# A change to a kernel

A Trainium2 kernel in Tile for eight cores. Each change is traced through the code before it is run; then its result is given, and at the end why.

## The inputs

From the reference program:

~~~python
D_MODEL = 2048
BATCH = 1
SEQ = 512
DEPTH = 1
BRANCH_W = D_MODEL // 2
HEAD_DIM = 128
N_HEADS_A = BRANCH_W // HEAD_DIM
DH_A = HEAD_DIM // 2
DV_A = HEAD_DIM
N_HEADS_B = BRANCH_W // HEAD_DIM
N_KV_B = N_HEADS_B // 4
GROUP_B = N_HEADS_B // N_KV_B
DH_B = HEAD_DIM
ROPE_THETA = 10000.0
GRID_W = 64
Q_BLOCK = 128
EPS = 1e-6
COL_SIZES = (
    N_HEADS_A * 2 * DH_A,
    N_HEADS_A * 2 * DH_A,
    N_HEADS_A * DV_A,
    BRANCH_W,
    N_HEADS_B * DH_B,
    N_KV_B * DH_B,
    N_KV_B * DH_B,
    BRANCH_W,
    D_MODEL,
    D_MODEL,
)
COL_TOTAL = int(sum(COL_SIZES))
SPLIT_POINTS = tuple(int(c) for c in np.cumsum(COL_SIZES)[:-1])
kernel_name = "hybrid_gated_diffattn_axialgqa_block"
_drawn_inputs = setup_float32
def setup_float32(seed: int = 0) -> dict:
    key = jax.random.key(0)
    ks = jax.random.split(key, 16)
    f32 = jnp.float32
    x = jax.random.normal(ks[0], (BATCH, SEQ, D_MODEL), f32)
    norm_g = 1.0 + 0.01 * jax.random.normal(ks[1], (DEPTH, D_MODEL), f32)
    w_in = jax.random.normal(ks[2], (DEPTH, D_MODEL, COL_TOTAL), f32) * D_MODEL ** -0.5
    lambda_q1 = 0.1 * jax.random.normal(ks[3], (DEPTH, DH_A), f32)
    lambda_k1 = 0.1 * jax.random.normal(ks[4], (DEPTH, DH_A), f32)
    lambda_q2 = 0.1 * jax.random.normal(ks[5], (DEPTH, DH_A), f32)
    lambda_k2 = 0.1 * jax.random.normal(ks[6], (DEPTH, DH_A), f32)
    subln_g = 1.0 + 0.01 * jax.random.normal(ks[7], (DEPTH, DV_A), f32)
    q_norm_g = 1.0 + 0.01 * jax.random.normal(ks[8], (DEPTH, DH_B), f32)
    k_norm_g = 1.0 + 0.01 * jax.random.normal(ks[9], (DEPTH, DH_B), f32)
    w_out_a = jax.random.normal(ks[10], (DEPTH, BRANCH_W, D_MODEL), f32) * BRANCH_W ** -0.5
    w_out_b = jax.random.normal(ks[11], (DEPTH, BRANCH_W, D_MODEL), f32) * BRANCH_W ** -0.5
    w_o = jax.random.normal(ks[12], (DEPTH, D_MODEL, D_MODEL), f32) * D_MODEL ** -0.5
    final_g = 1.0 + 0.01 * jax.random.normal(ks[13], (D_MODEL,), f32)
    return {"x": x, "norm_g": norm_g, "w_in": w_in,
            "lambda_q1": lambda_q1, "lambda_k1": lambda_k1,
            "lambda_q2": lambda_q2, "lambda_k2": lambda_k2,
            "subln_g": subln_g, "q_norm_g": q_norm_g, "k_norm_g": k_norm_g,
            "w_out_a": w_out_a, "w_out_b": w_out_b, "w_o": w_o, "final_g": final_g}
def setup_float32(seed=0):
    import zlib
    import numpy as np
    out = dict(_drawn_inputs(seed))
    spreads = {}
    factors = {'norm_g': 8.0,
     'lambda_q1': 8.0,
     'lambda_k1': 5.961,
     'lambda_q2': 8.0,
     'lambda_k2': 2.728,
     'subln_g': 8.0,
     'q_norm_g': 8.0,
     'k_norm_g': 8.0,
     'final_g': 5.551}
    for name, (base, spread) in spreads.items():
        noise = np.random.default_rng([zlib.crc32(name.encode()), seed]).standard_normal(out[name].shape)
        drawn = base * np.exp(spread * noise) if base else spread * noise
        out[name] = __import__('jax').numpy.asarray(drawn.astype(out[name].dtype))
    for name, factor in factors.items():
        out[name] = (out[name] * factor).astype(out[name].dtype)
    return out
def setup_inputs():
    return {k: jnp.asarray(v).astype(jnp.bfloat16) for k, v in setup_float32(0).items()}
~~~

## The kernel

This version passes the check below.

~~~python
import numpy as np
from concourse import mybir
import concourse.bass as bass
from concourse.masks import make_identity
BF = mybir.dt.bfloat16
F16 = mybir.dt.float16
F32 = mybir.dt.float32
I32 = mybir.dt.int32
AF = mybir.ActivationFunctionType
OP = mybir.AluOpType
AX = mybir.AxisListType
EPS = 1e-6
GROUPS = [list(range(8))]
def input_shard_spec():
    return {}
def _tables():
    inv = 1.0 / (10000.0 ** (np.arange(0, 64, 2, dtype=np.float32) / np.float32(64)))
    s = np.arange(512, dtype=np.float32)
    angs = [s[:, None] * inv, np.floor(s / 64)[:, None] * inv, (s % 64)[:, None] * inv]
    cos = np.concatenate([np.concatenate([np.cos(a), np.cos(a)], 1) for a in angs], 1)
    sin = np.concatenate([np.concatenate([-np.sin(a), np.sin(a)], 1) for a in angs], 1)
    both = np.stack([cos, sin], 1).reshape(4, 128, 2, 192).transpose(1, 2, 0, 3)
    return np.ascontiguousarray(both.reshape(128, 2 * 4 * 192)).astype(np.float16)
def _kv_tables():
    full = _tables().reshape(128, 2, 4, 192)
    out = np.zeros((8, 128, 514), np.float16)
    for r in range(8):
        if r < 4:
            half = full[:, :, :, 64 + 64 * (r % 2):128 + 64 * (r % 2)]
            out[r, :, 512] = 1
        else:
            half = np.zeros((128, 2, 4, 64), np.float16)
            half[:, 0] = 1
            out[r, :, 513] = 1
        out[r, :, :512] = half.reshape(128, 512)
    return out
def kernel(tc, ins, outs):
    nc = tc.nc
    x, w = ins["x"], ins["w_in"]
    tab = nc.inline_tensor(_tables(), name="ropetab")
    kvtab = nc.inline_tensor(_kv_tables(), name="kvtab")
    out = outs[0]
    pid_sp = nc.sync.partition_id()
    o128 = nc.sync.snap(pid_sp * 128)
    o64 = nc.sync.snap(pid_sp * 64)
    o256 = nc.sync.snap(pid_sp * 256)
    ohalf = nc.sync.snap((pid_sp % 2) * 64)
    g2p = nc.gpsimd.snap((nc.gpsimd.partition_id() // 4) * 2)
    with (
        tc.sbuf_pool(name="sb", bufs=1) as sb,
        tc.psum_pool(name="ps", bufs=1) as ps,
        tc.manual_schedule(
            engines={mybir.EngineType.PE, mybir.EngineType.DVE, mybir.EngineType.Activation}
        ),
    ):
        def t(shape, dt, name, bufs=None, tag=None):
            kw = {}
            if bufs:
                kw = dict(bufs=bufs, tag=tag or name)
            return sb.tile(shape, dt, name=name, **kw)
        def acc(name, tag="f"):
            return ps.tile([128, 512], F32, name=name, tag=tag, bufs=2)
        def po(name, shape=(128, 512)):
            return ps.tile(list(shape), F32, name=name, tag="o", bufs=2)
        turn = [0]
        def bank(name):
            turn[0] += 1
            return ps.tile([128, 512], F32, name=name, tag=("tp", "kv")[turn[0] % 2], bufs=1)
        def rsqrt_steps(dst, src, n, scale, tagp):
            v = t([128, n], F32, tagp + "_v")
            h = t([128, n], F32, tagp + "_h")
            y = t([128, n], F32, tagp + "_y")
            q = t([128, n], F32, tagp + "_q")
            nc.vector.tensor_scalar(v[:], src, scale, EPS, op0=OP.mult, op1=OP.add)
            yield
            nc.vector.tensor_scalar(
                y[:].bitcast(I32), v[:].bitcast(I32), 1, None, op0=OP.logical_shift_right
            )
            nc.vector.tensor_scalar(h[:], v[:], -0.5, None, op0=OP.mult)
            yield
            nc.vector.tensor_scalar(
                y[:].bitcast(I32), y[:].bitcast(I32), -1.0, float(0x5F3759DF),
                op0=OP.mult, op1=OP.add,
            )
            for it in range(2):
                yield
                nc.vector.tensor_tensor(q[:], y[:], y[:], op=OP.mult)
                yield
                nc.vector.tensor_tensor(q[:], q[:], h[:], op=OP.mult)
                yield
                nc.vector.scalar_tensor_tensor(
                    dst if it == 1 else y[:], q[:], 1.5, y[:], op0=OP.add, op1=OP.mult
                )
        def rsqrt(*args):
            for _ in rsqrt_steps(*args):
                pass
        xt = t([128, 4, 2048], BF, "xt", bufs=1, tag="xm")
        gn16 = t([16, 128], BF, "gn16")
        w1 = t([128, 16, 4, 128], BF, "w1", bufs=1, tag="w1")
        wkv = t([128, 16, 64], BF, "wkv")
        wz = t([128, 16, 2, 128], BF, "wz", bufs=1, tag="wz")
        wg = t([128, 16, 2, 256], BF, "wg")
        rt = t([128, 2, 4, 192], F16, "rt", bufs=1, tag="rt")
        lam4 = t([128, 4, 64], BF, "lam4")
        gq = t([128, 128], BF, "gq")
        gk = t([128, 64], BF, "gk")
        kt = t([128, 514], F16, "kt")
        gs = t([128, 128], BF, "gs")
        gf = t([128, 256], BF, "gf")
        xr = x[0].rearrange("(s p) d -> p s d", p=128)
        wr = w[0].rearrange("(k p) c -> p k c", p=128)
        def load_x(c):
            nc.sync.dma_start(
                out=xt[:, :, c * 256:(c + 1) * 256], in_=xr[:, :, c * 256:(c + 1) * 256]
            )
        def load_gate(j, base, kk, n):
            ks = slice(n * kk, n * kk + n)
            nc.sync.dma_start(out=wg[:, ks, j, :], in_=wr[:, ks, bass.ds(o256 + base, 256)])
        def load_w1(k, n):
            ks = slice(k, k + n)
            for j, base in enumerate((4096, 0, 1024, 2048)):
                nc.sync.dma_start(
                    out=w1[:, ks, j, :], in_=wr[:, ks, bass.ds(o128 + base, 128)]
                )
        load_x(0)
        nc.scalar.dma_start(out=gn16[:], in_=ins["norm_g"][0].rearrange("(k p) -> k p", p=128))
        load_x(1)
        for c in range(8):
            ks = slice(2 * c, 2 * c + 4)
            if c % 2 == 0:
                load_gate(0, 6656, c // 2, 4)
            load_w1(2 * c, 2)
            if c % 2 == 0:
                nc.sync.dma_start(out=wkv[:, ks, :], in_=wr[:, ks, bass.ds(o64 + 5120, 64)])
            if c < 6:
                load_x(c + 2)
            if c == 5:
                nc.sync.dma_start(out=kt[:], in_=kvtab[bass.ds(pid_sp, 1), :, :].rearrange("r p c -> (r p) c"))
                nc.sync.dma_start(
                    out=gk[:], in_=ins["k_norm_g"][0, bass.ds(ohalf, 64)].partition_broadcast(128)
                )
        def load_small():
            nc.scalar.dma_start(out=rt[:], in_=tab[:, :].rearrange("p (a s c) -> p a s c", a=2, s=4))
            for tl, n in ((gq, "q_norm_g"), (gs, "subln_g")):
                nc.scalar.dma_start(out=tl[:], in_=ins[n][0].partition_broadcast(128))
            for j, n in enumerate(("lambda_q1", "lambda_k1", "lambda_q2", "lambda_k2")):
                nc.scalar.dma_start(out=lam4[:, j, :], in_=ins[n][0].partition_broadcast(128))
        for kk in range(2):
            for j, base in enumerate((3072, 5632)):
                ks = slice(8 * kk, 8 * kk + 8)
                nc.sync.dma_start(
                    out=wz[:, ks, j, :], in_=wr[:, ks, bass.ds(o128 + base, 128)]
                )
        idb = t([128, 128], BF, "idb")
        idh = t([128, 128], F16, "idh")
        onesh = t([128, 128], F16, "onesh")
        epst = t([128, 1], F32, "epst")
        nc.vector.memset(epst[:], EPS)
        warm = t([128, 512], BF, "warm", bufs=1, tag="junk")
        nc.vector.memset(warm[:], 0.0)
        wp = bank("wp")
        for i in range(8):
            nc.tensor.matmul(wp[:], warm[:, 0:128], warm[:], start=True, stop=True)
        make_identity(nc, idb[:])
        nc.vector.tensor_copy(idh[:], idb[:])
        nc.vector.memset(onesh[:], 1.0)
        xpb = [
            b[:].bitcast(BF).rearrange("p (h s c) -> p h s c", h=2, s=4)[:, 0]
            for b in (bank("xpb0"), po("xpb1"))
        ]
        nc.tensor.transpose(xpb[1][:, 0, 0:16], gn16[:], idb[0:16, 0:16])
        gT = t([128, 16], F32, "gT")
        nc.vector.tensor_copy(gT[:], xpb[1][:, 0, 0:16])
        xT = t([128, 16, 512], F16, "xT")
        qkv = [acc(f"qkv{s}", "sf"[s % 2]) for s in range(4)]
        kvp = bank("kvp")
        gpa = po("gpa")
        junk = t([128, 512], BF, "junk", bufs=1, tag="junk")
        ss = t([128, 4, 4], F32, "ss")
        def xpose(k):
            for s in range(4):
                nc.tensor.transpose(xpb[k % 2][:, s, :], xt[:, s, k * 128:(k + 1) * 128], idb[:])
            src = xpb[k % 2].rearrange("p a b -> p (a b)")
            nc.vector.tensor_scalar(xT[:, k, :], src, gT[:, k:k + 1], None, op0=OP.mult)
        def squares(h):
            for s in range(4):
                nc.scalar.activation(
                    junk[:], xt[:, s, h * 512:(h + 1) * 512], AF.Square, accum_out=ss[:, s, h:h + 1]
                )
        def proj_gate(k):
            nc.tensor.matmul(
                gpa[:], wg[:, k, 0, 0:128], xT[:, k, :], start=(k == 0), stop=(k == 15)
            )
        def proj_kv(k, s):
            nc.tensor.matmul(
                kvp[:, s * 64:(s + 1) * 64], xT[:, k, s * 128:(s + 1) * 128], wkv[:, k, :],
                start=(k == 0 and s == 0), stop=(k == 15), skip_group_check=True,
            )
        def proj(k, s):
            nc.tensor.matmul(
                qkv[s][:], xT[:, k, s * 128:(s + 1) * 128], w1[:, k].rearrange("p a b -> p (a b)"),
                start=(k == 0), stop=(k == 15),
            )
        TAIL = 12
        for h in range(4):
            squares(h)
            if h == 1:
                load_small()
        for k in range(4):
            xpose(k)
        done = 4
        for k in range(TAIL):
            proj_gate(k)
            for s in range(4):
                proj(k, s)
                if s == 1 and k == 10:
                    xpose(done)
                    done += 1
            for s in range(4):
                proj_kv(k, s)
            if done < 16:
                xpose(done)
                done += 1
        assert done == 16
        sst = t([128, 4], F32, "sst")
        nc.vector.reduce_sum(sst[:], ss[:], axis=AX.X)
        rstd = t([128, 4], F32, "rstd")
        rsqrt(rstd[:], sst[:], 4, 1.0 / 2048, "rx")
        hrstd = t([128, 4], F32, "hrstd")
        dgr = t([128, 4, 128], F16, "dgr")
        nlam = t([128, 1], F32, "nlam")
        def rest_of_stats():
            nc.vector.tensor_scalar(hrstd[:], rstd[:], 0.5, None, op0=OP.mult)
            for s in range(4):
                nc.vector.tensor_scalar(dgr[:, s, :], idh[:], rstd[:, s:s + 1], None, op0=OP.mult)
            lprod = t([128, 2, 64], F32, "lprod")
            nc.vector.tensor_tensor(lprod[:], lam4[:, 0::2, :], lam4[:, 1::2, :], op=OP.mult)
            lsum = t([128, 2], F32, "lsum")
            nc.vector.reduce_sum(lsum[:], lprod[:], axis=AX.X)
            lexp = t([128, 2], F32, "lexp")
            nc.scalar.activation(lexp[:], lsum[:], AF.Exp)
            nc.vector.scalar_tensor_tensor(
                nlam[:], lexp[:, 1:2], -0.2, lexp[:, 0:1], op0=OP.add, op1=OP.subtract
            )
        tabf = t([128, 2, 4, 384], F16, "tabf")
        tabk = t([128, 2, 4, 64], F16, "tabk")
        def swapped(ap):
            return ap.rearrange("p (b h f) -> p b h f", h=2, f=32)[:, :, ::-1, :]
        def blocks(ap):
            return ap.rearrange("p (b h f) -> p b h f", h=2, f=32)
        gsw = t([128, 128], BF, "gsw")
        flags = t([128, 2], F32, "flags")
        ge = t([128, 64], F32, "ge")
        gesw = t([128, 64], F32, "gesw")
        nc.gpsimd.tensor_copy(flags[:], kt[:, 512:514])
        nc.gpsimd.tensor_scalar(
            ge[:], gk[:], flags[:, 0:1], flags[:, 1:2], op0=OP.mult, op1=OP.add
        )
        nc.gpsimd.tensor_copy(blocks(gesw[:]), swapped(ge[:]))
        for a, gg in ((0, ge), (1, gesw)):
            nc.gpsimd.tensor_tensor(
                tabk[:, a], kt[:, 256 * a:256 * a + 256].rearrange("p (s c) -> p s c", s=4),
                gg[:].unsqueeze(1).to_broadcast([128, 4, 64]), op=OP.mult,
            )
        nc.gpsimd.tensor_copy(blocks(gsw[:]), swapped(gq[:]))
        for a, gg in ((0, gq), (1, gsw)):
            nc.gpsimd.tensor_copy(
                tabf[:, a, :, 128:384].rearrange("p s (b c) -> p s b c", b=4),
                rt[:, a, :, 0:64].unsqueeze(2).to_broadcast([128, 4, 4, 64]),
            )
            nc.gpsimd.tensor_tensor(
                tabf[:, a, :, 0:128], rt[:, a, :, 64:192],
                gg[:].unsqueeze(1).to_broadcast([128, 4, 128]), op=OP.mult,
            )
        wts = t([128, 32, 256], BF, "wts", bufs=1, tag="w1")
        woa, wob, wo = wts[:, 0:8], wts[:, 8:16], wts[:, 16:32]
        def load_out(dst, n, k, m):
            nc.sync.dma_start(
                out=dst[:, k:k + m],
                in_=ins[n][0].rearrange("(k p) c -> p k c", p=128)[:, k:k + m, bass.ds(o256, 256)],
            )
        xres = t([128, 4, 256], BF, "xres")
        kvm = t([128, 256], F16, "kvm")
        kvx = t([128, 264], F16, "kvx")
        kvall = t([128, 8, 264], F16, "kvall")
        oallA = t([128, 8, 512], BF, "oallA")
        oallB = t([128, 8, 512], BF, "oallB")
        mallt = t([128, 2, 8, 512], BF, "mallt", bufs=1, tag="xm")
        mall = [mallt[:, h] for h in range(2)]
        fallt = t([128, 4, 8, 258], BF, "fallt")
        def send(cc, j, dst, src):
            inc = cc.remote_dma_broadcast_einops(
                dst, src, remote_sem=cc.sems[j], repeat="R p f -> S p R f"
            )
            cc.wait_inc(cc.sems[j], inc, acquire=[dst])
        X = t([128, 4, 512], F16, "X")
        R = t([128, 4, 384], F16, "R")
        qTA = t([128, 512], F16, "qTA")
        kTA = t([128, 512], F16, "kTA")
        kqTB = t([128, 2, 512], F16, "kqTB")
        kTB, qTB = kqTB[:, 0], kqTB[:, 1]
        ssqk = t([128, 8], F32, "ssqk")
        ssp = t([128, 4], F32, "ssp")
        rqk = t([128, 8], F32, "rqk")
        scq = t([128, 4], F32, "scq")
        ZA = t([128, 4, 128], BF, "ZA")
        ZB = t([128, 4, 128], BF, "ZB")
        thg = t([128, 2, 2, 512], BF, "thg")
        rbc = t([128, 512], F16, "rbc")
        Rq = t([128, 4, 128], F16, "Rq")
        def rope(s):
            nc.scalar.activation(X[:, s, :], qkv[s][:], AF.Copy, scale=rstd[:, s:s + 1])
            t1 = t([128, 384], F16, "t1", bufs=2)
            t2 = t([128, 384], F16, "t2", bufs=2)
            nc.vector.tensor_tensor(t1[:], X[:, s, 0:384], tabf[:, 0, s, :], op=OP.mult)
            nc.vector.tensor_tensor(
                blocks(t2[:]), swapped(X[:, s, 0:384]), blocks(tabf[:, 1, s, :]), op=OP.mult
            )
            nc.vector.tensor_tensor(R[:, s, :], t1[:], t2[:], op=OP.add)
            jq = t([128, 128], F16, "jq", bufs=2)
            nc.scalar.activation(jq[:], X[:, s, 0:128], AF.Square, accum_out=ssqk[:, s:s + 1])
        def halves(b, dt=F16):
            return b[:].bitcast(dt).rearrange("p (h s c) -> p h s c", h=2, s=4)
        def rope_T(s):
            for j in range(2):
                nc.tensor.transpose(rT[j][:, s, :], R[:, s, (j + 1) * 128:(j + 2) * 128], idh[:])
        def flat(ap):
            return ap.rearrange("p a b -> p (a b)")
        later = []
        def z_post(s, zp):
            th_z = t([128, 256], F32, "th_z", bufs=2)
            zs = t([128, 256], F32, "zs", bufs=2)
            za = t([128, 128], F32, "za", bufs=2)
            def one():
                nc.scalar.activation(th_z[:], zp[:, 0:256], AF.Tanh, scale=hrstd[:, s:s + 1])
            def two():
                nc.vector.scalar_tensor_tensor(
                    zs[:], th_z[:], 1.0, zp[:, 0:256], op0=OP.add, op1=OP.mult
                )
                nc.gpsimd.tensor_scalar(ZB[:, s, :], zs[:, 128:256], hrstd[:, s:s + 1], None, op0=OP.mult)
                nc.gpsimd.tensor_scalar(za[:], zs[:, 0:128], hrstd[:, s:s + 1], 0.8, op0=OP.mult, op1=OP.mult)
                nc.gpsimd.tensor_tensor(ZA[:, s, :], za[:], gs[:], op=OP.mult)
            later.append([one, two])
        def gate_act(b, c, src):
            gt = t([128, 512], F32, "gt", bufs=2)
            def one():
                nc.vector.tensor_tensor(gt[:], src, rbc[:], op=OP.mult)
            def two():
                nc.scalar.activation(thg[:, b, c, :], gt[:], AF.Tanh, scale=0.5)
            later.append([one, two])
        def run_later(n=1):
            for _ in range(n):
                for steps in list(later):
                    steps.pop(0)()
                    if not steps:
                        later.remove(steps)
        def filler():
            for s in range(4):
                zp = acc(f"zp{s}")
                for k in range(16):
                    nc.tensor.matmul(
                        zp[:, 0:256], xT[:, k, s * 128:(s + 1) * 128],
                        wz[:, k].rearrange("p a b -> p (a b)"), start=(k == 0), stop=(k == 15),
                    )
                    if k == 15:
                        z_post(s, zp)
                    yield 1
            for b, c in ((0, 1), (1, 0), (1, 1)):
                gp = acc(f"gp{b}{c}")
                for k in range(16):
                    nc.tensor.matmul(
                        gp[:], wg[:, k, b, c * 128:(c + 1) * 128], xT[:, k, :],
                        start=(k == 0), stop=(k == 15),
                    )
                    if k == 15:
                        gate_act(b, c, gp[:])
                    yield 2
        fillit = filler()
        filled = [0]
        def fill(n):
            while n > 0:
                step = next(fillit, None)
                if step is None:
                    return
                n -= step
                filled[0] += step
        denA = t([128, 4, 2], F32, "denA")
        denB = t([128, 4], F32, "denB")
        vB = t([128, 4, 128], F16, "vB")
        kn = t([128, 4, 128], F16, "kn")
        def a_score(q, h):
            sp = acc(f"sA{q}{h}", "s")
            nc.tensor.matmul(
                sp[:], qTA[64 * h:64 * h + 64, q * 128:(q + 1) * 128],
                kTA[64 * h:64 * h + 64, :], start=True, stop=True,
            )
            return sp
        def row_max(sp):
            nb = t([128, 1], F32, "nb", bufs=4)
            nc.vector.reduce_max(nb[:], sp[:], axis=AX.X, negate=True)
            return nb
        def expo(sp, nb, h, den):
            P = t([128, 512], BF, f"P{h}", bufs=2)
            nc.scalar.activation(P[:], sp[:], AF.Exp, bias=nb[:], accum_out=den)
            return P
        def a_T(q, P1, P2, dg):
            pt = bank(f"ptA{q}")
            for kb in range(4):
                ks = slice(kb * 128, (kb + 1) * 128)
                nc.tensor.matmul(pt[:, ks], P1[:, ks], dg[:, 0], start=True, stop=False)
                nc.tensor.matmul(pt[:, ks], P2[:, ks], dg[:, 1], start=False, stop=True)
            return pt
        def pv(o, q, PT, V):
            for kb in range(4):
                nc.tensor.matmul(
                    o[:, q * 128:(q + 1) * 128], PT[:, kb * 128:(kb + 1) * 128], V(kb),
                    start=(kb == 0), stop=(kb == 3),
                )
        def kv_own():
            nc.vector.tensor_tensor(
                kvm[:].rearrange("p (s c) -> p s c", s=4),
                kvp[:, 0:256].rearrange("p (s c) -> p s c", s=4),
                rstd[:].unsqueeze(2).to_broadcast([128, 4, 64]), op=OP.mult,
            )
            for s in range(4):
                jk = t([128, 64], F16, "jk", bufs=2)
                nc.scalar.activation(
                    jk[:], kvm[:, s * 64:(s + 1) * 64], AF.Square, accum_out=ssp[:, s:s + 1]
                )
            k1 = t([128, 256], F16, "k1")
            k2 = t([128, 256], F16, "k2")
            nc.vector.tensor_tensor(k1[:], kvm[:], flat(tabk[:, 0]), op=OP.mult)
            nc.vector.tensor_tensor(blocks(k2[:]), swapped(kvm[:]), blocks(flat(tabk[:, 1])), op=OP.mult)
            nc.vector.tensor_tensor(kvx[:, 0:256], k1[:], k2[:], op=OP.add)
            hi = kvx[:, 256:260].bitcast(BF)
            nc.vector.tensor_copy(hi, ssp[:])
            nc.vector.tensor_tensor(kvx[:, 260:264].bitcast(BF), ssp[:], hi, op=OP.subtract)
        def b_kv_steps():
            nc.gpsimd.tensor_copy(
                vB[:].rearrange("p s (i c) -> p i s c", i=2),
                kvall[:, bass.ds(g2p + 4, 2), 0:256].rearrange("p i (s c) -> p i s c", s=4),
            )
            kst = t([128, 2, 8], BF, "kst")
            nc.gpsimd.tensor_copy(kst[:], kvall[:, bass.ds(g2p, 2), 256:264].bitcast(BF))
            nc.vector.reduce_sum(
                ssqk[:, 4:8], kst[:].rearrange("p i (h s) -> p s (i h)", h=2), axis=AX.X
            )
            yield
            yield from rsqrt_steps(rqk[:], ssqk[:], 8, 1.0 / 128, "rqk")
            yield
            nc.vector.tensor_scalar(scq[:], rqk[:, 0:4], 128.0 ** -0.5, None, op0=OP.mult)
            nc.gpsimd.tensor_tensor(
                kn[:].rearrange("p s (i c) -> p i s c", i=2),
                kvall[:, bass.ds(g2p, 2), 0:256].rearrange("p i (s c) -> p i s c", s=4),
                rqk[:, 4:8].unsqueeze(1).unsqueeze(3).to_broadcast([128, 2, 4, 64]), op=OP.mult,
            )
            nc.gpsimd.tensor_tensor(
                Rq[:], R[:, :, 0:128], scq[:].unsqueeze(2).to_broadcast([128, 4, 128]), op=OP.mult
            )
        def b_qkT():
            pk = halves(bank("pk"))
            for j, src in enumerate((kn, Rq)):
                for s in range(4):
                    nc.tensor.transpose(pk[:, j, s, :], src[:, s, :], idh[:])
            nc.vector.tensor_copy(
                kqTB[:].rearrange("p a b -> p (a b)"), pk.rearrange("p j s c -> p (j s c)")
            )
        def b_score(q):
            sp = acc(f"sB{q}", "s")
            nc.tensor.matmul(sp[:], qTB[:, q * 128:(q + 1) * 128], kTB, start=True, stop=True)
            return sp
        def b_T(q, PB):
            pt = halves(bank(f"ptB{q}"), BF)[:, 0]
            for kb in range(4):
                nc.tensor.transpose(pt[:, kb, :], PB[:, kb * 128:(kb + 1) * 128], idb[:])
            PT = t([128, 512], BF, "PT", bufs=2)
            nc.vector.tensor_copy(PT[:], flat(pt))
            return PT
        ro = t([128, 4], F32, "ro")
        so = t([128, 4], F32, "so")
        def subln_steps():
            ri = t([128, 4], F32, "ri")
            sn = t([128, 4], F32, "sn")
            nc.vector.tensor_tensor(ri[:], denA[:, :, 0], denA[:, :, 1], op=OP.mult)
            yield
            nc.vector.reciprocal(ri[:], ri[:])
            yield
            nc.vector.tensor_tensor(sn[:], ri[:], ri[:], op=OP.mult)
            yield
            nc.vector.tensor_tensor(sn[:], sn[:], so[:], op=OP.mult)
            yield
            yield from rsqrt_steps(ro[:], sn[:], 4, 1.0 / 128, "ro")
            yield
            nc.vector.tensor_tensor(ro[:], ro[:], ri[:], op=OP.mult)
        def o_square(oA, q):
            jo = t([128, 128], BF, "jo", bufs=2)
            nc.scalar.activation(jo[:], oA[:, q * 128:(q + 1) * 128], AF.Square, accum_out=so[:, q:q + 1])
        def gate_o(og, q, o, sc, Z):
            nc.vector.scalar_tensor_tensor(
                og[:, q, :], o[:, q * 128:(q + 1) * 128], sc[:, q:q + 1], Z[:, q, :],
                op0=OP.mult, op1=OP.mult,
            )
        def gate_T(p, og, q):
            nc.tensor.transpose(p[:, q, :], og[:, q, :], idb[:])
        def step(it, n):
            for _ in range(n):
                next(it, None)
        def load_late():
            load_out(woa, "w_out_a", 0, 2)
            for kk in range(4):
                load_gate(1, 8704, kk, 4)
            load_out(woa, "w_out_a", 2, 6)
            load_out(wob, "w_out_b", 0, 8)
            load_out(wo, "w_o", 0, 8)
            load_out(wo, "w_o", 8, 8)
            nc.sync.dma_start(out=xres[:], in_=xr[:, :, bass.ds(o256, 256)])
            nc.sync.dma_start(
                out=gf[:], in_=ins["final_g"][bass.ds(o256, 256)].partition_broadcast(128)
            )
        with tc.collective(
            replica_groups=GROUPS,
            shared_outs=[kvall[:], oallA[:], oallB[:], mallt[:], fallt[:]], sems=9,
        ) as cc:
            for k in range(TAIL, 16):
                for s in range(4):
                    proj_kv(k, s)
            kv_own()
            send(cc, 0, kvall[:], kvx[:])
            rest_of_stats()
            rbp = bank("rbp")
            for s in range(4):
                for k in range(TAIL, 16):
                    proj(k, s)
                if s == 3:
                    load_late()
                if s == 0:
                    for k in range(TAIL, 16):
                        proj_gate(k)
                    for i in range(4):
                        nc.tensor.matmul(
                            rbp[:, i * 128:(i + 1) * 128], onesh[:], dgr[:, i, :], start=True, stop=True
                        )
                    nc.scalar.copy(rbc[:], rbp[:])
                    rT = [halves(po("rTq"))[:, 0], halves(bank("rTk"))[:, 0]]
                rope(s)
                if s == 3:
                    rope_T(0)
            fill(3)
            rope_T(1)
            fill(5)
            rope_T(2)
            fill(5)
            rope_T(3)
            nc.scalar.copy(kTA[:], flat(rT[1]))
            nc.vector.tensor_scalar(qTA[:], flat(rT[0]), 0.125, None, op0=OP.mult)
            fill(5)
            sA = [a_score(0, 0), a_score(0, 1)]
            bkv = b_kv_steps()
            step(bkv, 3)
            oA = po("oA")
            oB = po("oB")
            vA = lambda kb: X[:, kb, 384:512]
            vBf = lambda kb: vB[:, kb, :]
            nb = [row_max(sA[0])]
            step(bkv, 1)
            nb.append(row_max(sA[1]))
            step(bkv, 2)
            gate_act(0, 0, gpa[:])
            P = [expo(sA[h], nb[h], h, denA[:, 0, h:h + 1]) for h in range(2)]
            run_later()
            fill(8)
            PTs = [None] * 4
            FA, FA2, FB = 4, 2, 4
            for q in range(4):
                nxt = [a_score(q + 1, 0)] if q < 3 else [b_score(0)]
                fill(FA)
                dg = t([128, 2, 128], BF, "dg", bufs=2)
                nc.vector.tensor_scalar(
                    dg[:, 1], idb[:], denA[:, q, 0:1], nlam[:], op0=OP.mult, op1=OP.mult
                )
                nbn = [row_max(nxt[0])]
                nc.vector.tensor_scalar(dg[:, 0], idb[:], denA[:, q, 1:2], None, op0=OP.mult)
                step(bkv, 2)
                nxt.append(a_score(q + 1, 1) if q < 3 else b_score(1))
                fill(FA2)
                if q > 0:
                    pv(oA, q - 1, PTs[q - 1], vA)
                pt = a_T(q, P[0], P[1], dg)
                nbn.append(row_max(nxt[1]))
                if q < 3:
                    P = [expo(nxt[h], nbn[h], h, denA[:, q + 1, h:h + 1]) for h in range(2)]
                else:
                    P = [expo(nxt[h], nbn[h], 0, denB[:, h:h + 1]) for h in range(2)]
                PTs[q] = t([128, 512], BF, "PT", bufs=2)
                nc.scalar.copy(PTs[q][:], pt[:])
                step(bkv, 4)
                if q == 2:
                    b_qkT()
                run_later()
            ogA = t([128, 4, 128], BF, "ogA")
            ogB = t([128, 4, 128], BF, "ogB")
            rdB = t([128, 4], F32, "rdB")
            sub = subln_steps()
            PTb = [None] * 4
            for q in range(4):
                PTb[q] = b_T(q, P[0])
                P = P[1:]
                if q == 0:
                    fill(2)
                    pv(oA, 3, PTs[3], vA)
                else:
                    pv(oB, q - 1, PTb[q - 1], vBf)
                    fill(2)
                if q < 2:
                    sp = b_score(q + 2)
                    nbq = row_max(sp)
                    P.append(expo(sp, nbq, 0, denB[:, q + 2:q + 3]))
                if q == 1:
                    for i in range(4):
                        o_square(oA, i)
                if q >= 1:
                    step(sub, 5)
                run_later()
                fill(FB)
            pv(oB, 3, PTb[3], vBf)
            fill(64 - filled[0])
            step(sub, 100)
            run_later(2)
            pA = halves(bank("oTA"), BF)[:, 0]
            pB = halves(bank("oTB"), BF)[:, 0]
            oTA = t([128, 512], BF, "oTsA")
            oTB = t([128, 512], BF, "oTsB")
            for q in range(4):
                gate_o(ogA, q, oA, ro, ZA)
            nc.vector.reciprocal(rdB[:], denB[:])
            fill(8)
            for q in range(4):
                gate_T(pA, ogA, q)
            nc.scalar.copy(oTA[:], flat(pA))
            send(cc, 1, oallA[:], oTA[:])
            for q in range(4):
                gate_o(ogB, q, oB, rdB, ZB)
            fill(8)
            for q in range(4):
                gate_T(pB, ogB, q)
            nc.scalar.copy(oTB[:], flat(pB))
            send(cc, 2, oallB[:], oTB[:])
            fill(16)
            run_later(2)
            fill(32)
            run_later(2)
            fill(1000)
            run_later(2)
            for h in range(2):
                hs = slice(h * 256, (h + 1) * 256)
                ys = []
                for b, (wt, oall) in enumerate(((woa, oallA), (wob, oallB))):
                    y = acc(f"y{h}{b}", "fs"[b])
                    for c in range(2):
                        for k in range(8):
                            nc.tensor.matmul(
                                y[:, c * 256:(c + 1) * 256], wt[:, k, c * 128:(c + 1) * 128],
                                oall[:, k, hs], start=(k == 0), stop=(k == 7),
                            )
                    m = t([128, 2, 256], BF, f"m{b}", bufs=2)
                    nc.vector.scalar_tensor_tensor(
                        m[:], thg[:, b, :, hs], 1.0, y[:].rearrange("p (c s) -> p c s", c=2),
                        op0=OP.add, op1=OP.mult,
                    )
                    ys.append(m)
                mT = t([128, 512], BF, "mT", bufs=2)
                nc.vector.tensor_tensor(
                    mT[:], ys[0][:].rearrange("p c s -> p (c s)"), ys[1][:].rearrange("p c s -> p (c s)"), op=OP.add
                )
                send(cc, 3 + h, mall[h], mT[:])
            ots = t([128, 2, 8, 256], BF, "ots", bufs=1, tag="wz")
            for s in range(4):
                h, sl = s // 2, s % 2
                yo = acc(f"yo{s}")
                for k in range(16):
                    lo = (k % 2) * 256 + sl * 128
                    nc.tensor.matmul(
                        yo[:, 0:256], mall[h][:, k // 2, lo:lo + 128],
                        wo[:, k, :], start=(k == 0), stop=(k == 15),
                    )
                fin = t([128, 258], BF, "fin", bufs=2)
                xn = t([128, 256], F32, "xn", bufs=2)
                nc.vector.scalar_tensor_tensor(
                    xn[:], yo[:, 0:256], 0.5, xres[:, s, :], op0=OP.mult, op1=OP.add
                )
                jf = t([128, 256], BF, "jf", bufs=2)
                fsq = t([128, 1], F32, "fsq", bufs=2)
                nc.scalar.activation(jf[:], xn[:], AF.Square, accum_out=fsq[:])
                nc.vector.tensor_tensor(fin[:, 0:256], xn[:], gf[:], op=OP.mult)
                nc.vector.tensor_copy(fin[:, 256:257], fsq[:])
                nc.vector.tensor_tensor(fin[:, 257:258], fsq[:], fin[:, 256:257], op=OP.subtract)
                fall = fallt[:, s]
                send(cc, 5 + s, fall, fin[:])
                fs = t([128, 1], F32, f"fs{s}")
                nc.vector.reduce_sum(fs[:], fall[:, :, 256:258], axis=AX.XY)
                fr = t([128, 1], F32, f"fr{s}")
                nc.scalar.activation(fr[:], fs[:], AF.Sqrt, bias=epst[:], scale=1.0 / 2048)
                nc.vector.reciprocal(fr[:], fr[:])
                ot = ots[:, s % 2]
                nc.vector.tensor_scalar(ot, fall[:, :, 0:256], fr[:], None, op0=OP.mult)
                nc.sync.dma_start(
                    out=out[0, s * 128:(s + 1) * 128, :], in_=ot.rearrange("p r c -> p (r c)")
                )
~~~

## The check

Each version is built for the chip and then run in the instruction-level simulator with its race detector on. The run must end, and the outputs must be finite and agree with the reference within bounds. A version can fail by a data race, a semaphore race, a deadlock, NaN or inf, wrong values, a read of memory that it has not written, or a refusal by the build. The simulator fills memory that was never written with NaN and refuses most reads of bytes that still belong to an earlier tile. Tile gives a tile its slot at its first write; tiles of one tag take their slots in the order in which the code first writes them, while other ready work may be reordered; a deadlock over slots is found when the kernel is built.

## Change 1, to the kernel above

~~~diff
--- before.py
+++ after.py
@@ -570,7 +570,7 @@
             run_later()
             fill(8)
             PTs = [None] * 4
-            FA, FA2, FB = 4, 2, 4
+            FA, FA2, FB = 8, 4, 8
             for q in range(4):
                 nxt = [a_score(q + 1, 0)] if q < 3 else [b_score(0)]
                 fill(FA)
~~~

### Trace

1. The diff has one hunk. `FA, FA2, FB = 4, 2, 4` becomes `8, 4, 8`. These numbers feed `fill(FA)` and `fill(FA2)` in the first attention loop and `fill(FB)` in the second. They set where the later `filler()` matmuls fall in the TensorE stream, and so when the PSUM tiles `zp2`, `zp3`, `gp01`, `gp10`, `gp11` (tag `"f"`, `bufs=2`) are first written. No shape, semaphore or index changes.

2. Total work: `zp` gives 4 × 16 × 1 = 64 units and `gp` gives 3 × 16 × 2 = 96, so 160. `fill` stops when the generator ends, so asking for more early only moves work forward. `fill(64 - filled[0])` with a negative argument does nothing, because the test is `while n > 0`. The old sums before it were 26 + 24 + 24 = 74 and the new ones are 26 + 48 + 40 = 114; both make that call empty. Nothing is lost or repeated in the arithmetic.

3. Slots of tag `"f"`: `qkv1` and `qkv3` take the two slots first (`"sf"[s % 2]`). `zp0` follows `qkv1` and `zp1` follows `qkv3`, whose readers in `rope` come before the first `fill`. `zp2` then needs the slot of `zp0`, and `zp3` that of `zp1`. `zp2` is first written at unit 33, its k = 0 matmul.

4. Who must finish with `zp0` before that? `z_post` queues two steps: `one` is the ScalarE `Tanh` reading `zp[:, 0:256]`, and `two` is the VectorE `scalar_tensor_tensor` reading `zp[:, 0:256]` again. Each `run_later()` emits one step per entry. The slot is free only after `two`.

5. Units before the loop: `fill(3)`, `fill(5)`, `fill(5)`, `fill(5)` reach 3, 8, 13, 18. `zp0` ends at unit 16, so its entry is queued there. The `run_later()` after the `expo` pair emits `zp0`'s `one`, along with the first step of `gate_act(0, 0, ...)`. `fill(8)` reaches 26, inside `zp1`. At loop entry `zp0`'s `two` is still pending.

6. Old trip q = 0: 26 + 4 = 30, then 30 + 2 = 32. Unit 32 ends `zp1`; `zp2` is not begun. `run_later()` at the foot of the trip emits `zp0`'s `two`. At q = 1 units 33 to 36 write `zp2` with `two` already placed ahead of anything that depends on them. The old constants stop exactly at the boundary.

7. New trip q = 0: `fill(FA)` goes from 26 to 34. Units 33 and 34 write `zp2` while `zp0`'s `two` has not been emitted; it comes only at the `run_later()` closing this trip. Is that merely a delay, or can `two` not be reached?

8. `tc.manual_schedule` names PE, DVE and Activation, so each of those streams keeps code order. TensorE order in q = 0: `a_score(1, 0)`, units 27 to 34, `a_score(1, 1)`, units 35 to 38, then `a_T`. VectorE order: the `dg[:, 1]` scaling, `row_max(nxt[0])`, `dg[:, 0]`, two `bkv` steps, `row_max(nxt[1])`, and only then `zp0`'s `two`.

9. The chain follows. Unit 33 waits for the slot of `zp0`, released by `two`. `two` stands behind `row_max(nxt[1])` on VectorE. That reduction reads the tile written by `a_score(1, 1)`. `a_score(1, 1)` stands behind unit 33 on TensorE. The cycle closes. Since `tc.manual_schedule` keeps both in code order, neither stream can pass its blocked head.

10. Could the other `"f"` slot serve? It holds `zp1`, completed at unit 32 by the same `fill(FA)`; its two readers are not emitted before the foot of this trip either, and lie on queues behind the same waits. Could `a_score(1, 1)` itself be the part that moves? Its tag is `"s"`, but its place after `fill(FA)` in the code is fixed. No route round the cycle remains.

11. Could `zp2` overwrite `zp0` early instead, making this a stale read? A slot passes on only after all accessors of the earlier tile, `two` included, so the writer blocks and no bytes are taken. Later places, such as q = 1 to 3 and the `FB` loop, lie beyond the stop and do not affect which fault is first.

12. Weighing: the arithmetic, shapes and space are unharmed. The wait cycle between unit 33, `a_score(1, 1)`, `row_max(nxt[1])` and `zp0`'s `two` holds on every timing, since all three streams are fixed. The forecast is a deadlock over the `"f"` slots, found when the kernel is built.

Verdict before the run: it deadlocks (chance of passing: 3 in 100).

### Result

The version deadlocked.

~~~text
concourse.bass_interp.DeadlockException: Deadlock detected!
Tile zp2_689 (needed by I-690, InstMatmult from kernel.py::361) is waiting for a slot of tag 'f' of pool 'ps' (bufs=2); all of that tag's slots are held by zp0_608, zp1_636.
If the tiles on a line above must be live at the same time, raise bufs= for their tag or give some of them another tag.
Core 0, ins I-691, InstMatmult from kernel.py::361 deadlocked waiting for instruction I-690, InstMatmult from kernel.py::361 to start in instruction I-691
Core 0, ins I-700, InstMatmult from kernel.py::393 deadlocked waiting for instruction I-691, InstMatmult from kernel.py::361 to start in instruction I-700
Core 0, ins I-701, InstMatmult from kernel.py::361 deadlocked waiting for instruction I-700, InstMatmult from kernel.py::393 to start in instruction I-701
Core 0, ins I-701, InstMatmult from kernel.py::361 deadlocked waiting for instruction I-691, InstMatmult from kernel.py::361 to start in instruction I-701
Core 0, ins I-706, InstMatmult from kernel.py::410 deadlocked waiting for instruction I-704, InstMatmult from kernel.py::361 to start in instruction I-706
Core 0, ins I-707, InstMatmult from kernel.py::411 deadlocked waiting for instruction I-706, InstMatmult from kernel.py::410 to start in instruction I-707
Core 0, ins I-708, InstMatmult from kernel.py::410 deadlocked waiting for instruction I-707, InstMatmult from kernels/tile_own_3
~~~

## Trying a fix

Step 9 found it: I-690, first write of `zp2`, needs tag 'f', held by `zp0` and `zp1`; I-700 (line 393, likely `a_score(1, 1)`) waits behind it. `zp3` at unit 49 would repeat this. One `run_later()` before every filler tile retires the tile two back.

~~~diff
--- before.py
+++ after.py
@@ -357,4 +357,5 @@
         def filler():
             for s in range(4):
+                run_later()
                 zp = acc(f"zp{s}")
                 for k in range(16):
@@ -367,4 +368,5 @@
                     yield 1
             for b, c in ((0, 1), (1, 0), (1, 1)):
+                run_later()
                 gp = acc(f"gp{b}{c}")
                 for k in range(16):
~~~

Each entry gets its first step by the next filler tile's start and its second by the one after, so both readers precede the slot's reuse in code at any fill size. At most two entries of a kind wait, which fits the two buffers of `th_z` and `gt`. Values are unchanged. The risk is a hidden wait among the earlier `gp` tiles, of which `gp10` and `gp11` take their weights from `load_late`; no cycle is visible there. Chance of passing: 93 in 100.

The patched version passed the check.

The run confirms that fills of 8, 4 and 8 pass once `run_later()` stands before each filler tile; it was not run on a chip. The patch cures the fault for the check. It gives up the old placing of `zp0`'s and `zp1`'s readers behind attention work. By count the pass before the `gp` tiles is not needed; no run tested it alone. The try's sentence that `zp3` at unit 49 would repeat the fault is wrong: that unit falls in `fill(FA2)` of trip q = 1, behind `a_score(2, 1)`, so `row_max(nxt[1])` and then `zp1`'s `two` can run while it waits. By count, a single pass between `fill(8)` and the loop, which emits `zp0`'s `two`, would also do; it was not run.

## Why change 1 failed

The deciding rule comes from the code and the check's description: where an engine keeps code order, a tile of a full tag can be first written on it only when every accessor of the tile it replaces can finish without work placed behind that write on that engine. Under `tc.manual_schedule` the named engines keep code order. Before the change the fill sizes alone protected these lines: trip q = 0 ended on a tile boundary, and nothing in `filler()` tied a new tile to its predecessor's readers.

On a chip. The build stops while the instructions are being ordered, so no program exists and nothing reaches a chip.

The trace in hindsight. The forecast of a deadlock was right. Step 9 decided it and holds. The counts of steps 2, 5 and 7 hold when redone: sums of 74 and 114, 18 and 26 before the loop, 34 after `fill(FA)`; `fill(FA2)` then ends at 38.

Step 8's VectorE list leaves out `step(bkv, 4)`, which also stands between `row_max(nxt[1])` and `two`; the cycle is unaffected. That the streams keep code order is borne out by the message for TensorE only. Its printed part has no VectorE line, so that leg rests on the code.

The result settles the question of step 7: a stop, not a delay. Step 11 set the later places aside as not affecting the first fault. By count they hold no second cycle: at unit 49 `zp1`'s second reader is still to come in the code, but nothing that it waits for stands behind that unit on TensorE. The patched version keeps all three larger fill sizes. None of the three sizes was run alone.

To carry over. When more filler matmuls are moved ahead in a fixed-order TensorE stream, count the unit at which each tile beyond the tag's `bufs` is first written. Then check that the last reader of the tile whose slot it needs does not stand, on its own engine, behind work that waits for a later matmul. Emitting that reader before the new tile's first write keeps this true for any fill size.
